# A change to a kernel

A Trainium2 kernel in raw Bass. Each change is traced through the code before it is run; then its result is given, and at the end why.

## The inputs

From the reference program:

~~~python
D_MODEL = 2048
BATCH = 1
SEQ = 256
DEPTH = 1
RET_HEADS = 8
RET_DK = 128
RET_DV = 256
RET_CHUNK = 128
ROPE_BASE = 10000.0
SWA_Q_HEADS = 16
SWA_KV_HEADS = 4
SWA_HEAD_DIM = 64
SWA_WINDOW = 128
SWA_BLOCK = 128
D_FF = 5632
CONV_WIDTH = 3
RMS_EPS = 1e-6
RET_QK_W = RET_HEADS * RET_DK
RET_V_W = RET_HEADS * RET_DV
SWA_Q_W = SWA_Q_HEADS * SWA_HEAD_DIM
SWA_KV_W = SWA_KV_HEADS * SWA_HEAD_DIM
IN_WIDTHS = (RET_QK_W, RET_QK_W, RET_V_W, RET_V_W, SWA_Q_W, SWA_KV_W, SWA_KV_W, D_MODEL, D_MODEL)
IN_WIDTH = sum(IN_WIDTHS)
IN_SPLITS = tuple(int(s) for s in np.cumsum(IN_WIDTHS)[:-1])
kernel_name = "hybrid_retention_swa_sink_convffn"
_drawn_inputs = setup_inputs
def setup_inputs(seed: int = 0) -> dict:
    key = jax.random.key(seed)
    ks = jax.random.split(key, 16)
    f = jnp.float32
    L = DEPTH
    def nrm(k, shape, scale):
        return jax.random.normal(k, shape, f) * scale
    return {
        "x": jax.random.normal(ks[0], (BATCH, SEQ, D_MODEL), f),
        "g_pre_mix": 1.0 + nrm(ks[1], (L, D_MODEL), 0.02),
        "w_in": nrm(ks[2], (L, D_MODEL, IN_WIDTH), D_MODEL ** -0.5),
        "w_ret_o": nrm(ks[3], (L, RET_V_W, D_MODEL), RET_V_W ** -0.5),
        "w_swa_o": nrm(ks[4], (L, SWA_Q_W, D_MODEL), SWA_Q_W ** -0.5),
        "w_out": nrm(ks[5], (L, D_MODEL, D_MODEL), D_MODEL ** -0.5),
        "swa_sinks": nrm(ks[6], (L, SWA_Q_HEADS), 0.5),
        "g_post_mix": 1.0 + nrm(ks[7], (L, D_MODEL), 0.02),
        "g_pre_ffn": 1.0 + nrm(ks[8], (L, D_MODEL), 0.02),
        "w_up": nrm(ks[9], (L, D_MODEL, 2 * D_FF), D_MODEL ** -0.5),
        "conv_w": nrm(ks[10], (L, CONV_WIDTH, 2 * D_FF), CONV_WIDTH ** -0.5),
        "conv_b": nrm(ks[11], (L, 2 * D_FF), 0.01),
        "w_down": nrm(ks[12], (L, D_FF, D_MODEL), D_FF ** -0.5),
        "g_post_ffn": 1.0 + nrm(ks[13], (L, D_MODEL), 0.02),
    }
def setup_inputs(seed=0):
    import zlib
    import numpy as np
    out = dict(_drawn_inputs(seed))
    spreads = {}
    factors = {'swa_sinks': 5.094,
     'g_post_mix': 3.433,
     'g_pre_ffn': 3.452,
     'conv_b': 6.883,
     'g_post_ffn': 4.806}
    for name, (base, spread) in spreads.items():
        noise = np.random.default_rng([zlib.crc32(name.encode()), seed]).standard_normal(out[name].shape)
        drawn = base * np.exp(spread * noise) if base else spread * noise
        out[name] = __import__('jax').numpy.asarray(drawn.astype(out[name].dtype))
    for name, factor in factors.items():
        out[name] = (out[name] * factor).astype(out[name].dtype)
    return out
~~~

## The kernel

This version passes the check below. Parts that the changes do not touch are left out, as marked.

~~~python
from contextlib import ExitStack
import numpy as np
import concourse.bass as bass
from concourse import mybir
ALU = mybir.AluOpType
ACT = mybir.ActivationFunctionType
AX = mybir.AxisListType
F32 = mybir.dt.float32
F32R = mybir.dt.float32r
I32 = mybir.dt.int32
P = 128
D_MODEL = 2048
SEQ = 256
TT = SEQ // P
KT = D_MODEL // P
RET_HEADS, RET_DK, RET_DV = 8, 128, 256
SWA_HEADS, SWA_KV, SWA_DH, WINDOW = 16, 4, 64, 128
D_FF = 5632
EPS = 1e-6
NB = 512
CHUNK = 2048
HALF = CHUNK // 2
RAW_SLOTS = 4
# ... lines 24 to 26 left out
RQ_AT = SV_AT + SWA_KV * SWA_DH
RK_AT = RQ_AT + RET_HEADS * RET_DK
RV_AT = RK_AT + RET_HEADS * RET_DK
SQ_AT = RV_AT + RET_HEADS * RET_DV
RG_AT = SQ_AT + SWA_HEADS * SWA_DH
GR_AT = RG_AT + RET_HEADS * RET_DV
GS_AT = GR_AT + D_MODEL
PROJ_W = GS_AT + D_MODEL
PROJ_BLOCKS = PROJ_W // NB
G_MERGE = PROJ_BLOCKS
# ... lines 37 to 39 left out
G_DOWN = G_UP + UP_GROUPS
DOWN_GROUPS = D_FF // (4 * P)
GROUPS = G_DOWN + DOWN_GROUPS
# ... lines 43 to 51 stand in the diff
def fill_bank(f):
    return 4 + f % 4
def build(nc, weights, x, g_pre, g_ffn, g_post_mix, g_post_ffn, sinks, conv, ident, decay, rope, band, out):
    with ExitStack() as ctx:
        base = (nc.sbuf_base + 31) // 32 * 32
        def place(name, shape, dt, at):
            return nc.alloc_sbuf_tensor_at(name, shape, dt, offset=base + at)
        def sem(name):
            return ctx.enter_context(nc.semaphore(name))
        RAW_AT = 0
        HI_AT = RAW_AT + RAW_SLOTS * CHUNK * 4
        LO_AT = HI_AT + HALF_SLOTS * HALF * 4
        XT_AT = LO_AT + HALF_SLOTS * HALF * 4
        NAT0_AT = XT_AT + KT * 2 * SEQ * 4
        NAT1_AT = NAT0_AT + PROJ_W * 4
        X_AT = NAT1_AT + PROJ_W * 4
        SMALL_AT = X_AT + TT * D_MODEL * 4
        raw = place("raw", [P, RAW_SLOTS, CHUNK], F32, RAW_AT)
        w_hi = place("w_hi", [P, HALF_SLOTS, HALF], F32R, HI_AT)
        w_lo = place("w_lo", [P, HALF_SLOTS, HALF], F32R, LO_AT)
        xt = place("xt", [P, KT, 2, SEQ], F32R, XT_AT)
        nat = place("nat", [P, TT, PROJ_W], F32, NAT0_AT)
        x_in = place("x_in", [P, TT, D_MODEL], F32, X_AT)
# ... lines 75 to 77 left out
        swa_qk = place("swa_qk", [P, 2, TT, P], F32, X_AT + 12288)
        swa_qk_t = place("swa_qk_t", [P, 2, SEQ], F32, X_AT + 14336)
# ... lines 80 to 86 left out
        gate_t = place("gate_t", [P, 2, TT, NB], F32, NAT0_AT + RQ_AT * 4)
        swa_xt = place("swa_xt", [P, 8, 2, SEQ], F32R, X_AT)
# ... lines 89 to 100 left out
        def tile(name, shape):
            at, size = small[0], 4 * int(np.prod(shape[1:]))
# ... lines 103 to 109 left out
        x_ss = tile("x_ss", [P, TT])
        x_rms = tile("x_rms", [P, TT])
        ret_ss = tile("ret_ss", [P, RET_HEADS, TT])
        ret_rms = tile("ret_rms", [P, RET_HEADS, TT])
# ... lines 114 to 125 left out
        x2_rms = tile("x2_rms", [P, TT])
        down_ss = tile("down_ss", [P, TT, 4])
        rs_v = tile("rs_v", [P, RET_HEADS * TT])
# ... lines 129 to 135 stand in the diff
        gain_mix_landed = sem("gain_mix_landed")
        gain_ffn_landed = sem("gain_ffn_landed")
        raw_landed = [sem(f"raw_landed{i}") for i in range(RAW_SLOTS)]
        hi_ready = sem("hi_ready")
        lo_ready = sem("lo_ready")
        weights_used = sem("weights_used")
        fill_done = sem("fill_done")
# ... lines 143 to 148 stand in the diff
        qk_rotated = sem("qk_rotated")
        swa_staged = sem("swa_staged")
        ret_t_done = sem("ret_t_done")
# ... lines 152 to 157 left out
        swa_t_copied = sem("swa_t_copied")
# ... lines 159 to 162 left out
        swa_pt_copied = sem("swa_pt_copied")
        swa_av_done = sem("swa_av_done")
        swa_out = sem("swa_out")
# ... lines 166 to 172 stand in the diff
        x2_ready = sem("x2_ready")
        x2_squared = sem("x2_squared")
        diag_ready = sem("diag_ready")
# ... lines 176 to 186 left out
        def pair(f):
            return ps[:, fill_bank(f), :].rearrange("p (q t) -> p q t", q=2)
        def mix_view(kt, n, part):
            at = (kt % 8) * 2 * SEQ
# ... lines 191 to 215 stand in the diff
                    sp.dma_start(raw[:, j, :], wv[bass.ds(g, 1), j].rearrange("a p n -> p (a n)"))\
                      .then_inc(raw_landed[j], 16)
            ov = out.rearrange("(t p) n -> p t n", p=P)
            for t in range(TT):
                for c in range(2):
                    cols = slice(c * 1024, (c + 1) * 1024)
                    sp.wait_ge(result, 2 * t + c + 1)
                    sp.dma_start(ov[:, t, cols], y_out[:, t, cols]).then_inc(stored, 16)
            sp.wait_ge(stored, 16 * 2 * TT)
        @block.gpsimd
        def _(pool):
            for k, (dst, src) in enumerate(((ident_sb, ident), (g_pre_sb, g_pre), (g_ffn_sb, g_ffn),
                                            (sinks_sb, sinks), (conv_sb, conv))):
                pool.dma_start(dst[:], src).then_inc(small_landed[k], 16)
            pool.wait_ge(fill_done, FILL_RET)
            pool.wait_ge(x_rms_ready, 1)
# ... lines 232 to 238 stand in the diff
                lo = qk[:, :, :, bass.ds(RET_DK * s, 64)]
                hi = qk[:, :, :, bass.ds(RET_DK * s + 64, 64)]
                for n, (half, table) in enumerate(((lo, 0), (hi, 1), (lo, 1), (hi, 0))):
                    last = pool.tensor_tensor(rot_tmp[:, n], half, rope_sb[:, table], ALU.mult)
                last.then_inc(pool_order, 1)
                pool.wait_ge(pool_order, s + 1)
# ... lines 245 to 253 stand in the diff
            def heads(i, first):
                for u in range(2):
                    s = 2 * i + u
                    if not (first and u == 0):
# ... lines 258 to 266 stand in the diff
            pool.wait_ge(ret_gated, 4)
            pool.dma_start(nat[:, :, RG_AT:GR_AT], x.rearrange("(t p) n -> p t n", p=P))\
                .then_inc(x_again_landed, 16)
            pool.wait_ge(weights_used, H_OUT)
            pool.dma_start(gain_mix[:], g_post_mix).then_inc(gain_mix_landed, 16)
            pool.wait_ge(fill_done, FILL_H2 + 8)
            pool.dma_start(gain_ffn[:], g_post_ffn).then_inc(gain_ffn_landed, 16)
# ... lines 274 to 281 stand in the diff
                                     raw[:, k // 2, (k % 2) * HALF:(k % 2 + 1) * HALF],
                                     ACT.Copy).then_inc(hi_ready, 1)
            def high(f, scale=1.0, gain=None):
                act.wait_ge(fill_done, f + 1)
                if gain is None:
                    nc.scalar.activation(fill_target(f, 0), pair(f), ACT.Copy, scale=scale)\
                        .then_inc(fill_hi, 1)
                    return
                kt = 2 * (f % 8) if f < FILL_H2 else 2 * (f - FILL_H2)
                for q in range(2):
                    last = nc.scalar.activation(fill_target(f, 0)[:, q, :], pair(f)[:, q, :], ACT.Copy,
                                                scale=gain[:, kt + q:kt + q + 1])
                last.then_inc(fill_hi, 1)
            def evict(m, bank):
                act.wait_ge(weights_used, 8 * m + 8)
                for t in range(TT):
                    last = nc.scalar.activation(nat[:, t, bass.ds(NB * m, NB)], ps[:, bank + t, :],
                                                ACT.Copy, scale=x_rms[:, t:t + 1])
                last.then_inc(z_free, 1)
            act.wait_ge(small_landed[1], 16)
# ... lines 302 to 307 stand in the diff
                for u in range(2):
                    for k in range(8):
                        split_hi(2 * i + 1 + u, k)
                        if k == 3:
                            evict(2 * i + u, 2 * u)
            with act.Fori(0, 4) as i:
                for u in range(2):
                    s = 2 * i + u
                    for k in range(8):
                        split_hi(2 * i + 11 + u, k)
                        if k == 3:
                            evict(2 * i + 10 + u, 2 * u)
                            act.wait_ge(ret_t_done, s + 1)
# ... lines 321 to 328 stand in the diff
                                for t, cols in ((0, slice(0, P)), (1, slice(P, 3 * P))):
                                    j = 2 * a + t
                                    nc.scalar.activation(swa_p[:, a, cols], swa_p[:, a, cols], ACT.Exp,
                                                         bias=swa_neg[:, j:j + 1], scale=SWA_DH ** -0.5,
                                                         accum_out=swa_sum[:, j:j + 1])
                            nc.scalar.activation(swa_se[:], swa_sd[:], ACT.Exp).then_inc(swa_exp, 1)
                        if k == 6:
                            act.wait_ge(ret_av_done, s + 1)
                            for t in range(TT):
                                nc.scalar.activation(qk_t[:, t, :], ps[:, 4, t * RET_DV:(t + 1) * RET_DV],
                                                     ACT.Square, accum_out=ret_ss[:, bass.ds(s, 1), t])
                            nc.scalar.activation(nat[:, :, bass.ds(RV_AT + RET_DV * s, RET_DV)],
                                                 ps[:, 4, :].rearrange("p (t v) -> p t v", t=TT),
                                                 ACT.Copy).then_inc(ret_out, 1)
                        if k == 7:
                            act.wait_ge(swa_pt_done, s + 1)
# ... lines 345 to 362 stand in the diff
                    if n == 0:
                        if k == 3:
                            evict(PROJ_BLOCKS - 1, 0)
                            act.wait_ge(weights_used, H_MERGE)
# ... lines 367 to 377 stand in the diff
            def squares(half, done_at, dst, banks, ss, signal):
                act.wait_ge(weights_used, done_at)
                for b, bank in enumerate(banks):
                    nb = 2 * half + b
                    for t in range(TT):
                        nc.scalar.activation(dst(t, nb), ps[:, bank + t, :], ACT.Square,
                                             accum_out=ss[:, t, nb:nb + 1]).then_inc(signal, 1)
            def mixed_out(t, nb):
                return nat[:, t, GS_AT + NB * nb:GS_AT + NB * (nb + 1)]
            for p_ in range(2):
                for k in range(16):
# ... lines 389 to 391 left out
                    if p_ == 1 and k == 3:
                        act.wait_ge(mixed_ready, 4)
# ... lines 394 to 397 left out
            for t in range(TT):
                act.wait_ge(x2_ready, t + 1)
                nc.scalar.activation(nat[:, t, GS_AT:PROJ_W], x2[:, t, :], ACT.Square,
                                     accum_out=x2_ss[:, t:t + 1]).then_inc(x2_squared, 1)
# ... lines 402 to 411 left out
            def up_group_out(i, k, bank):
                if k == 3:
                    act.wait_ge(weights_used, H_UP + 8 * i + 8)
                    nc.scalar.activation(up_lo[:], ps[:, bank:bank + 4, SEQ:2 * SEQ], ACT.Copy)\
                        .then_inc(up_low, 1)
                if k == 4:
# ... lines 418 to 422 left out
                    last.then_inc(tap0, 1)
# ... lines 424 to 458 left out
            for nb in range(4):
                act.wait_ge(weights_used, H_DOWN + 80 + 2 * nb + 2)
                for t in range(TT):
                    nc.scalar.activation(y_out[:, t, nb * NB:(nb + 1) * NB], ps[:, 2 * nb + t, :], ACT.Square,
                                         accum_out=down_ss[:, t, nb:nb + 1]).then_inc(down_squared, 1)
        @block.vector
        def _(dve):
            chain = [0]
            def link(ins):
                ins.then_inc(order, 1)
                chain[0] = chain[0] + 1
                dve.wait_ge(order, chain[0])
            def split_lo(g, k):
                dve.wait_ge(hi_ready, 8 * g + k + 1)
                nc.vector.tensor_tensor(w_lo[:, k % HALF_SLOTS, :],
                                        raw[:, k // 2, (k % 2) * HALF:(k % 2 + 1) * HALF],
                                        w_hi[:, k % HALF_SLOTS, :].bitcast(F32), ALU.subtract)\
                    .then_inc(lo_ready, 1)
            def low(f, scale=1.0, gain=None):
                dve.wait_ge(fill_hi, f + 1)
                hi = fill_target(f, 0).bitcast(F32)
                if gain is None:
                    nc.vector.scalar_tensor_tensor(out=fill_target(f, 1), in0=pair(f), scalar=scale, in1=hi,
                                                   op0=ALU.mult, op1=ALU.subtract).then_inc(fill_lo, 1)
                    return
                kt = 2 * (f % 8) if f < FILL_H2 else 2 * (f - FILL_H2)
                for q in range(2):
                    last = nc.vector.scalar_tensor_tensor(
                        out=fill_target(f, 1)[:, q, :], in0=pair(f)[:, q, :],
                        scalar=gain[:, kt + q:kt + q + 1], in1=hi[:, q, :],
                        op0=ALU.mult, op1=ALU.subtract)
                last.then_inc(fill_lo, 1)
            def rsqrt(y, ss, n, width):
                v, t = rs_v[:, 0:n], rs_t[:, 0:n]
                link(nc.vector.tensor_scalar(v, ss, 1.0 / width, EPS, ALU.mult, ALU.add))
                link(nc.vector.tensor_scalar(y.bitcast(I32), v.bitcast(I32), -0.5, RSQRT_MAGIC,
                                             ALU.mult, ALU.add))
                for _ in range(3):
                    link(nc.vector.tensor_tensor(t, y, y, ALU.mult))
                    link(nc.vector.tensor_tensor(t, t, v, ALU.mult))
                    link(nc.vector.tensor_scalar(t, t, -0.5, 1.5, ALU.mult, ALU.add))
                    link(nc.vector.tensor_tensor(y, y, t, ALU.mult))
            dve.wait_ge(small_landed[1], 16)
# ... lines 502 to 515 stand in the diff
                for k in range(8):
                    split_lo(g, k)
            dve.wait_ge(tables_landed[0], 16)
# ... lines 519 to 521 left out
            start = chain[0]
            with dve.Fori(0, 4) as i:
                for u in range(2):
# ... lines 525 to 555 left out
                    for a in range(2):
                        for t in range(TT):
                            j = 2 * a + t
                            last = nc.vector.tensor_scalar(
                                nat[:, t, bass.ds(SQ_AT + P * s + SWA_DH * a, SWA_DH)],
                                ps[:, 6, SWA_DH * j:SWA_DH * (j + 1)], swa_rden[:, j:j + 1], None, ALU.mult)
                    last.then_inc(swa_out, 1)
            chain[0] = start + 8 * LINKS
            dve.wait_ge(ret_out, RET_HEADS)
# ... lines 565 to 598 stand in the diff
                for k in range(12):
                    split_lo(G_MERGE + (12 * n + k) // 8, (12 * n + k) % 8)
                    if n == 0:
# ... lines 602 to 619 stand in the diff
                    for t in range(TT):
                        dve.wait_ge(out_squared, 4 * half + 2 * b + t + 1)
                        nc.vector.tensor_tensor(nat[:, t, GS_AT + NB * nb:GS_AT + NB * (nb + 1)],
                                                ps[:, bank + t, :], gain_mix[:, NB * nb:NB * (nb + 1)],
                                                ALU.mult).then_inc(out_scaled, 1)
            for p_ in range(2):
                for k in range(16):
# ... lines 627 to 633 stand in the diff
                        dve.wait_ge(gain_mix_landed, 16)
                        scale_out(0, (2, 4))
            for k in range(4):
                split_lo(G_UP, k)
            scale_out(1, (0, 6))
            link(nc.vector.tensor_reduce(tot_ss[:], out_ss[:], AX.X, ALU.add))
# ... lines 640 to 642 left out
            for t in range(TT):
                nc.vector.scalar_tensor_tensor(out=x2[:, t, :], in0=nat[:, t, GS_AT:PROJ_W],
                                               scalar=out_rms[:, t:t + 1], in1=nat[:, t, RG_AT:GR_AT],
                                               op0=ALU.mult, op1=ALU.add).then_inc(x2_ready, 1)
            dve.wait_ge(x2_squared, 2)
            rsqrt(x2_rms[:], x2_ss[:], TT, D_MODEL)
            for t in range(TT):
                last = nc.vector.tensor_scalar(diag[:, t, :], ident_sb[:], x2_rms[:, t:t + 1], None, ALU.mult)
            last.then_inc(diag_ready, 1)
# ... lines 652 to 662 left out
            def up_group_out(i, k, bank):
                if k == 3:
                    dve.wait_ge(up_low, i + 1)
                    nc.vector.tensor_tensor(up_pad[:, :, 2:SEQ + 2], ps[:, bank:bank + 4, 0:SEQ], up_lo[:],
                                            ALU.add).then_inc(up_free, 1)
                if k == 5:
# ... lines 669 to 677 left out
                    last.then_inc(taps, 1)
                if k == 7:
                    dve.wait_ge(gelu, i + 1)
                    nc.vector.tensor_tensor(y_t[:, bass.ds(2 * i, 2), :], conv_o[:, 0:2, :], gelu_o[:],
                                            ALU.mult).then_inc(y_ready, 1)
# ... lines 683 to 723 left out
            for t in range(TT):
                for c in range(2):
                    cols = slice(c * 1024, (c + 1) * 1024)
                    nc.vector.scalar_tensor_tensor(out=y_out[:, t, cols], in0=y_out[:, t, cols],
                                                   scalar=out_rms[:, t:t + 1], in1=x2[:, t, cols],
                                                   op0=ALU.mult, op1=ALU.add).then_inc(result, 1)
        @block.tensor
        def _(pe):
            mm = nc.tensor.matmul
            def products(h, k, left, bank, first, last, wait=None):
                if wait is not None:
                    pe.wait_ge(*wait)
                pe.wait_ge(lo_ready, h + 1)
                hi, lo = w_hi[:, k % HALF_SLOTS, :], w_lo[:, k % HALF_SLOTS, :]
                for q in range(2):
                    cols = slice(q * NB, (q + 1) * NB)
                    for t in range(TT):
                        o = ps[:, bank + t, :]
                        mm(o, left(q, 0, t), hi[:, cols], start=first and q == 0, stop=False,
                           skip_group_check=True)
                        mm(o, left(q, 0, t), lo[:, cols], start=False, stop=False, skip_group_check=True)
                        ins = mm(o, left(q, 1, t), hi[:, cols], start=False, stop=last and q == 1,
                                 skip_group_check=True)
                ins.then_inc(weights_used, 1)
            def from_xt(kt0):
                return lambda q, part, t: xt[:, kt0 + q, part, t * P:(t + 1) * P]
            def fill(f, source, diagonal=None):
                if f >= 4:
                    pe.wait_ge(fill_lo, f - 3)
                for q in range(2):
                    for t in range(TT):
                        o = ps[:, fill_bank(f), q * SEQ + t * P:q * SEQ + (t + 1) * P]
                        if diagonal is None:
                            ins = nc.tensor.transpose(o, source(q, t), ident_sb[:])
                        else:
# ... lines 759 to 766 stand in the diff
            for k in range(8):
                if k < 7:
                    fill_x(k + 1)
                products(k, k, from_xt(2 * k), 0, k == 0, k == 7, wait=(fill_lo, k + 1))
            def projection(m, k, bank):
                wait = (z_free, m) if k == 0 else None
                products(8 * m + k, k, from_xt(2 * k), bank, k == 0, k == 7, wait=wait)
            with pe.Fori(0, 5) as i:
# ... lines 775 to 781 stand in the diff
                        at = w * SEQ + t * P
# ... lines 783 to 789 stand in the diff
                ins.then_inc(swa_t_done, 1)
            def scores(s):
                pe.wait_ge(ret_t_copied, s + 1)
                mm(ps[:, 6, 0:SEQ], qk_t[:, 1, 0:P], qk_t[:, 0, :], start=True, stop=True)
                mm(ps[:, 6, SEQ:3 * P], qk_t[:, 1, P:SEQ], qk_t[:, 0, P:SEQ], start=True, stop=True)\
                    .then_inc(ret_s_done, 1)
                pe.wait_ge(swa_t_copied, s + 1)
                for a in range(2):
                    rows = slice(64 * a, 64 * a + 64)
# ... lines 799 to 810 left out
            def window_transposes(s):
                pe.wait_ge(swa_exp, s + 1)
                for a in range(2):
                    for j in range(3):
                        cols = slice(j * P, (j + 1) * P)
                        ins = nc.tensor.transpose(ps[:, 7 - 2 * a, cols], swa_p[:, a, cols], ident_sb[:])
                ins.then_inc(swa_pt_done, 1)
            def window_out(s, kv):
                pe.wait_ge(swa_pt_copied, s + 1)
                v = [nat[:, t, bass.ds(SV_AT + SWA_DH * kv, SWA_DH)] for t in range(TT)]
                for a in range(2):
                    o = [ps[:, 6, SWA_DH * (2 * a + t):SWA_DH * (2 * a + t + 1)] for t in range(TT)]
# ... lines 823 to 826 left out
            with pe.Fori(0, 4) as i:
                for u in range(2):
# ... lines 829 to 835 stand in the diff
                            retention_out(s)
                        if k == 4:
                            window_transposes(s)
# ... lines 839 to 886 stand in the diff
                    kt0 = 4 * group + 2 * e
# ... lines 888 to 897 stand in the diff
                             lambda q, part, t: mix_view(kt0 + q, 1, part)[:, 0, t * P:(t + 1) * P],
                             banks[b], group == 0 and e == 0, group == 3 and e == 1,
                             wait=(fill_lo, FILL_MIX + kt0 // 2 + 1) if p_ == 0 else None)
            def up_half(i, k, bank):
                if k == 0 and not (isinstance(i, int) and i == 0):
# ... lines 903 to 905 left out
                kt0 = k % 4 * 4
                for q in range(4):
                    kt = kt0 + q
                    for f in range(2):
                        o = ps[:, bank + 2 * (k // 4) + f, :]
                        cols = slice(q * 2 * P + f * P, q * 2 * P + (f + 1) * P)
# ... lines 912 to 915 left out
                ins.then_inc(weights_used, 1)
# ... lines 917 to 921 left out
            for k in range(8):
# ... lines 923 to 925 left out
                if k < 4:
                    pe.wait_ge(fill_lo, FILL_H2 + 2 * k + 2)
# ... lines 928 to 950 left out
def _tables():
# ... lines 952 to 961 left out
    q, k = np.arange(P)[:, None], np.arange(P)[None, :]
    same = np.where(k <= q, 0.0, MASKED)
    before = np.where(k > q, 0.0, MASKED)
    band = np.concatenate([same, before, same], axis=1).astype(np.float32)
    return np.eye(P, dtype=np.float32), decay, rope, band
def _weight_stream(w_in, w_ret_o, w_swa_o, w_out, w_up, w_down):
    def blocks(w):
        k, n = w.shape
# ... lines 970 to 976 stand in the diff
    parts.append(up.transpose(4, 3, 0, 2, 1, 5))
    down = w_down.reshape(DOWN_GROUPS, 4, P, 4, NB)
    parts.append(down.transpose(0, 3, 2, 1, 4))
    return np.concatenate([a.reshape(-1, P, CHUNK) for a in parts], axis=0)
def kernel(x, g_pre_mix, w_in, w_ret_o, w_swa_o, w_out, swa_sinks, g_post_mix,
# ... lines 982 to 1006 left out
~~~

## The check

Each version is built for the chip and then run in the instruction-level simulator with its race detector on. The run must end, and the outputs must be finite and agree with the reference within bounds. A version can fail by a data race, a semaphore race, a deadlock, NaN or inf, wrong values, a read of memory that it has not written, or a refusal by the build. The simulator fills memory that was never written with NaN and refuses most reads of bytes that still belong to an earlier tile.

## Change 1, to the kernel above

~~~diff
--- before.py
+++ after.py
@@ -43,9 +43,9 @@
 H_MERGE, H_OUT, H_UP, H_DOWN = (8 * g for g in (G_MERGE, G_OUT, G_UP, G_DOWN))
 FF_TILES = D_FF // P
 FILL_H = 0
-FILL_RET = FILL_H + KT // 2
-FILL_SWA = FILL_RET + KT // 2
-FILL_MIX = FILL_SWA + 4
+FILL_SWA = FILL_H + KT // 2
+FILL_RET = FILL_SWA + 4
+FILL_MIX = FILL_RET + KT // 2
 FILL_H2 = FILL_MIX + KT // 2
 MASKED = -3.0e38
 RSQRT_MAGIC = float(0x5F3759DF)
@@ -129,7 +129,8 @@
         rs_t = tile("rs_t", [P, RET_HEADS * TT])
         diag = place("diag", [P, TT, P], F32, NAT0_AT + RG_AT * 4 - 2048)
         ps = ctx.enter_context(nc.psum_tensor("ps", [P, 8, NB], F32))
-        x_landed = [sem(f"x_landed{i}") for i in range(4)]
+        x_landed = [sem(f"x_landed{i}") for i in range(8)]
+        first_landed = [sem(f"first_landed{i}") for i in range(8)]
         small_landed = [sem(f"small_landed{i}") for i in range(5)]
         tables_landed = [sem(f"tables_landed{i}") for i in range(3)]
         x_again_landed = sem("x_again_landed")
@@ -143,6 +144,7 @@
         fill_hi = sem("fill_hi")
         fill_lo = sem("fill_lo")
         order = sem("order")
+        x_squared = sem("x_squared")
         x_rms_ready = sem("x_rms_ready")
         z_free = sem("z_free")
         pool_order = sem("pool_order")
@@ -166,7 +168,7 @@
         gate_tanh = sem("gate_tanh")
         ret_gated = sem("ret_gated")
         swa_gate_tanh = sem("swa_gate_tanh")
-        ret_merged = sem("ret_merged")
+        swa_merged = sem("swa_merged")
         mixed_ready = sem("mixed_ready")
         out_squared = sem("out_squared")
         out_scaled = sem("out_scaled")
@@ -191,25 +193,21 @@
             v = mix_t[:, kt // 8, at:at + n * 2 * SEQ].rearrange("p (q l t) -> p q l t", q=n, l=2)
             return v[:, :, part, :]
         def fill_target(f, part):
-            if f < FILL_SWA:
-                b = (f % 8) * 2
-                return xt[:, b:b + 2, part, :]
-            if f < FILL_MIX:
-                b = (f - FILL_SWA) * 2
-                return swa_xt[:, b:b + 2, part, :]
-            if f < FILL_H2:
+            if FILL_MIX <= f < FILL_H2:
                 return mix_view((f - FILL_MIX) * 2, 2, part)
-            b = (f - FILL_H2) * 2
-            return xt[:, b:b + 2, part, :]
+            target, start = ((xt, FILL_H) if f < FILL_SWA else (swa_xt, FILL_SWA) if f < FILL_RET
+                             else (xt, FILL_RET) if f < FILL_MIX else (xt, FILL_H2))
+            b = (f - start) * 2
+            return target[:, b:b + 2, part, :]
         block = ctx.enter_context(nc.Block())
         @block.sync
         def _(sp):
             xv = x.rearrange("(t p) n -> p t n", p=P)
             wv = weights.rearrange("(g j) p n -> g j p n", j=RAW_SLOTS)
-            for j in range(RAW_SLOTS):
-                cols = slice(j * NB, (j + 1) * NB)
-                sp.dma_start(x_in[:, :, cols], xv[:, :, cols]).then_inc(x_landed[j], 16)
-                sp.dma_start(raw[:, j, :], wv[0, j]).then_inc(raw_landed[j], 16)
+            for k in range(8):
+                cols, part = slice(2 * P * k, 2 * P * (k + 1)), slice(k % 2 * HALF, (k % 2 + 1) * HALF)
+                sp.dma_start(x_in[:, :, cols], xv[:, :, cols]).then_inc(x_landed[k], 16)
+                sp.dma_start(raw[:, k // 2, part], wv[0, k // 2][:, part]).then_inc(first_landed[k], 16)
             with sp.Fori(1, GROUPS) as g:
                 for j in range(RAW_SLOTS):
                     sp.wait_ge(lo_ready, 8 * g + 2 * j - 6)
@@ -232,7 +230,7 @@
             for k, (dst, src) in enumerate(((decay_sb, decay), (rope_sb, rope), (band_sb, band))):
                 pool.dma_start(dst[:], src).then_inc(tables_landed[k], 16)
             pool.wait_ge(tables_landed[1], 16)
-            pool.wait_ge(z_free, 12)
+            pool.wait_ge(z_free, 6)
             qk = nat[:, :, RQ_AT:RV_AT].rearrange("p t (w c) -> p w t c", w=2)
             step = [0]
             def rotate(s):
@@ -245,9 +243,9 @@
                 pool.tensor_tensor(qk_rot[:, :, :, 0:64], rot_tmp[:, 0], rot_tmp[:, 1], ALU.subtract)
                 pool.tensor_tensor(qk_rot[:, :, :, 64:128], rot_tmp[:, 2], rot_tmp[:, 3], ALU.add)\
                     .then_inc(qk_rotated, 1)
-            def stage(s, kv):
-                pool.tensor_copy(swa_qk[:, 0], nat[:, :, bass.ds(SQ_AT + P * s, P)])
-                for a in range(2):
+            def stage(s, kv, with_k):
+                last = pool.tensor_copy(swa_qk[:, 0], nat[:, :, bass.ds(SQ_AT + P * s, P)])
+                for a in range(2 * with_k):
                     last = pool.tensor_copy(swa_qk[:, 1, :, 64 * a:64 * a + 64],
                                             nat[:, :, bass.ds(SK_AT + SWA_DH * kv, SWA_DH)])
                 last.then_inc(swa_staged, 1)
@@ -258,9 +256,11 @@
                         pool.wait_ge(ret_t_done, s)
                         pool.wait_ge(qk_rotated, s)
                     rotate(s)
+                    if first:
+                        pool.wait_ge(z_free, 11 + u)
                     if not (first and u == 0):
                         pool.wait_ge(swa_t_done, s)
-                    stage(s, i)
+                    stage(s, i, u == 0)
             heads(0, True)
             with pool.Fori(1, 4) as i:
                 heads(i, False)
@@ -274,8 +274,10 @@
         @block.scalar
         def _(act):
             def split_hi(g, k):
-                if k % 2 == 0:
-                    act.wait_ge(raw_landed[k // 2], 16 * (g + 1))
+                if isinstance(g, int) and g == 0:
+                    act.wait_ge(first_landed[k], 16)
+                elif k % 2 == 0:
+                    act.wait_ge(raw_landed[k // 2], 16 * g)
                 if not (isinstance(g, int) and 8 * g + k < HALF_SLOTS):
                     act.wait_ge(weights_used, 8 * g + k - (HALF_SLOTS - 1))
                 nc.scalar.activation(w_hi[:, k % HALF_SLOTS, :],
@@ -302,6 +304,8 @@
             for k in range(8):
                 high(FILL_H + k, gain=g_pre_sb)
                 split_hi(0, k)
+            nc.scalar.activation(nat[:, 1, GS_AT:PROJ_W], x_in[:, 1, :], ACT.Square,
+                                 accum_out=x_ss[:, 1:2]).then_inc(x_squared, 1)
             nc.scalar.activation(swa_se[:, 0:1], g_pre_sb[:, 0:1], ACT.Copy).then_inc(z_free, 1)
             act.wait_ge(x_rms_ready, 1)
             with act.Fori(0, 5) as i:
@@ -321,8 +325,9 @@
                             nc.scalar.activation(qk_t[:], ps[:, 4, :].rearrange("p (w t) -> p w t", w=2),
                                                  ACT.Copy).then_inc(ret_t_copied, 1)
                             act.wait_ge(swa_t_done, s + 1)
-                            nc.scalar.activation(swa_qk_t[:], ps[:, 5, :].rearrange("p (w t) -> p w t", w=2),
-                                                 ACT.Copy).then_inc(swa_t_copied, 1)
+                            new = SEQ * (2 - u)
+                            nc.scalar.activation(swa_qk_t[:].rearrange("p w t -> p (w t)")[:, 0:new],
+                                                 ps[:, 5, 0:new], ACT.Copy).then_inc(swa_t_copied, 1)
                         if k == 4:
                             act.wait_ge(swa_max, s + 1)
                             for a in range(2):
@@ -345,18 +350,19 @@
                             for a in range(2):
                                 last = nc.scalar.activation(swa_pt[:, a, :], ps[:, 7 - 2 * a, 0:3 * P], ACT.Copy)
                             last.then_inc(swa_pt_copied, 1)
-            with act.Fori(0, 2) as i:
-                for u in range(2):
-                    j = 2 * i + u
-                    for k in range(8):
-                        split_hi(2 * i + 19 + u, k)
-                        if k == 3:
-                            evict(2 * i + 18 + u, 2 * u)
-                            act.wait_ge(z_free, j + 17)
-                            nc.scalar.activation(gate_t[:, u], nat[:, :, bass.ds(RG_AT + NB * j, NB)],
-                                                 ACT.Tanh, scale=0.5).then_inc(gate_tanh, 1)
-                            gr = nat[:, :, bass.ds(GR_AT + NB * j, NB)]
-                            nc.scalar.activation(gr, gr, ACT.Tanh, scale=0.5)
+            for j in range(4):
+                for k in range(8):
+                    split_hi(19 + j, k)
+                    if k == 3:
+                        evict(18 + j, 2 * (j % 2))
+                        high(FILL_SWA + j)
+                    if k == 4:
+                        act.wait_ge(z_free, j + 17)
+                        nc.scalar.activation(gate_t[:, j % 2], nat[:, :, RG_AT + NB * j:RG_AT + NB * (j + 1)],
+                                             ACT.Tanh, scale=0.5).then_inc(gate_tanh, 1)
+                    if k == 5:
+                        gr = nat[:, :, GR_AT + NB * j:GR_AT + NB * (j + 1)]
+                        nc.scalar.activation(gr, gr, ACT.Tanh, scale=0.5)
             for n in range(4):
                 for k in range(12):
                     split_hi(G_MERGE + (12 * n + k) // 8, (12 * n + k) % 8)
@@ -367,11 +373,9 @@
                         if 3 <= k <= 6:
                             high(FILL_RET + 2 * (k - 3))
                             high(FILL_RET + 2 * (k - 3) + 1)
-                        if 7 <= k <= 10:
-                            high(FILL_SWA + k - 7)
                     elif k in (5, 6):
                         high(FILL_MIX + 2 * (n - 1) + k - 5, scale=0.5)
-                    if k == 8:
+                    if k == 6:
                         act.wait_ge(z_free, PROJ_BLOCKS + 1)
                         gs = nat[:, :, GS_AT + NB * n:GS_AT + NB * (n + 1)]
                         nc.scalar.activation(gs, gs, ACT.Tanh, scale=0.5).then_inc(swa_gate_tanh, 1)
@@ -502,14 +506,10 @@
             for k in range(8):
                 low(FILL_H + k, gain=g_pre_sb)
                 split_lo(0, k)
-                if k == 3:
-                    for j in range(4):
-                        dve.wait_ge(x_landed[j], 16)
-                if k in (4, 5):
-                    t = k - 4
-                    link(nc.vector.tensor_tensor_reduce(
-                        out=nat[:, t, GS_AT:PROJ_W], in0=x_in[:, t, :], in1=x_in[:, t, :], scale=1.0,
-                        scalar=0.0, op0=ALU.mult, op1=ALU.add, accum_out=x_ss[:, t:t + 1]))
+            link(nc.vector.tensor_tensor_reduce(
+                out=nat[:, 0, GS_AT:PROJ_W], in0=x_in[:, 0, :], in1=x_in[:, 0, :], scale=1.0,
+                scalar=0.0, op0=ALU.mult, op1=ALU.add, accum_out=x_ss[:, 0:1]))
+            dve.wait_ge(x_squared, 1)
             rsqrt(x_rms[:], x_ss[:], TT, D_MODEL)
             nc.vector.tensor_copy(x_ss[:], x_rms[:]).then_inc(x_rms_ready, 1)
             with dve.Fori(1, 11) as g:
@@ -565,34 +565,39 @@
             rr = ret_rms[:].rearrange("p h t -> p (h t)")
             rsqrt(rr, ret_ss[:].rearrange("p h t -> p (h t)"), RET_HEADS * TT, RET_DV)
             link(nc.vector.tensor_scalar(rr, rr, 0.5, None, ALU.mult))
-            start = chain[0]
-            with dve.Fori(0, 2) as i:
-                for u in range(2):
-                    j = 2 * i + u
-                    chain[0] = 2 * i + (start + u)
-                    for k in range(8):
-                        split_lo(2 * i + 19 + u, k)
-                        if k == 4:
-                            dve.wait_ge(gate_tanh, j + 1)
-                            rg = nat[:, :, bass.ds(RG_AT + NB * j, NB)]
-                            link(nc.vector.scalar_tensor_tensor(out=rg, in0=gate_t[:, u], scalar=1.0, in1=rg,
-                                                                op0=ALU.add, op1=ALU.mult))
-                        if k == 6:
-                            for a in range(2):
-                                for t in range(TT):
-                                    ret = nat[:, t, bass.ds(RV_AT + NB * j + RET_DV * a, RET_DV)]
-                                    last = nc.vector.scalar_tensor_tensor(
-                                        out=ret, in0=ret, scalar=ret_rms[:, bass.ds(2 * j + a, 1), t],
-                                        in1=nat[:, t, bass.ds(RG_AT + NB * j + RET_DV * a, RET_DV)],
-                                        op0=ALU.mult, op1=ALU.mult)
-                            last.then_inc(ret_gated, 1)
-            chain[0] = start + 4
+            for j in range(4):
+                for k in range(8):
+                    split_lo(19 + j, k)
+                    if k == 3:
+                        low(FILL_SWA + j)
+                    if k == 4:
+                        dve.wait_ge(gate_tanh, j + 1)
+                        rg = nat[:, :, RG_AT + NB * j:RG_AT + NB * (j + 1)]
+                        link(nc.vector.scalar_tensor_tensor(out=rg, in0=gate_t[:, j % 2], scalar=1.0, in1=rg,
+                                                            op0=ALU.add, op1=ALU.mult))
+                    if k == 6:
+                        for a in range(2):
+                            for t in range(TT):
+                                at = NB * j + RET_DV * a
+                                ret = nat[:, t, RV_AT + at:RV_AT + at + RET_DV]
+                                last = nc.vector.scalar_tensor_tensor(
+                                    out=ret, in0=ret, scalar=ret_rms[:, 2 * j + a, t:t + 1],
+                                    in1=nat[:, t, RG_AT + at:RG_AT + at + RET_DV],
+                                    op0=ALU.mult, op1=ALU.mult)
+                        last.then_inc(ret_gated, 1)
+            def gates(n):
+                return (nat[:, :, GR_AT + NB * n:GR_AT + NB * (n + 1)],
+                        nat[:, :, GS_AT + NB * n:GS_AT + NB * (n + 1)])
             def merge_swa(n):
+                dve.wait_ge(weights_used, H_MERGE + 12 * n + 4)
+                dve.wait_ge(swa_gate_tanh, n + 1)
+                gs = gates(n)[1]
+                nc.vector.scalar_tensor_tensor(out=gs, in0=gs, scalar=1.0, in1=ps[:, 2:4, :],
+                                               op0=ALU.add, op1=ALU.mult).then_inc(swa_merged, 1)
+            def merge_ret(n):
                 dve.wait_ge(weights_used, H_MERGE + 12 * n + 12)
-                dve.wait_ge(swa_gate_tanh, n + 1)
-                gs = nat[:, :, GS_AT + NB * n:GS_AT + NB * (n + 1)]
-                gr = nat[:, :, GR_AT + NB * n:GR_AT + NB * (n + 1)]
-                link(nc.vector.scalar_tensor_tensor(out=gs, in0=gs, scalar=1.0, in1=ps[:, 0:2, :],
+                gr, gs = gates(n)
+                link(nc.vector.scalar_tensor_tensor(out=gr, in0=gr, scalar=1.0, in1=ps[:, 0:2, :],
                                                     op0=ALU.add, op1=ALU.mult))
                 nc.vector.tensor_tensor(gr, gr, gs, ALU.add).then_inc(mixed_ready, 1)
             for n in range(4):
@@ -602,18 +607,13 @@
                         if 3 <= k <= 6:
                             low(FILL_RET + 2 * (k - 3))
                             low(FILL_RET + 2 * (k - 3) + 1)
-                        if 7 <= k <= 10:
-                            low(FILL_SWA + k - 7)
                     else:
                         if k == 3:
-                            merge_swa(n - 1)
+                            merge_ret(n - 1)
                         if k in (5, 6):
                             low(FILL_MIX + 2 * (n - 1) + k - 5, scale=0.5)
-                dve.wait_ge(weights_used, H_MERGE + 12 * n + 8)
-                gr = nat[:, :, GR_AT + NB * n:GR_AT + NB * (n + 1)]
-                link(nc.vector.scalar_tensor_tensor(out=gr, in0=gr, scalar=1.0, in1=ps[:, 2:4, :],
-                                                    op0=ALU.add, op1=ALU.mult))
-                nc.vector.tensor_copy(rs_t[:, 0:1], rs_v[:, 0:1]).then_inc(ret_merged, 1)
+                    if k == 8:
+                        merge_swa(n)
             def scale_out(half, banks):
                 for b, bank in enumerate(banks):
                     nb = 2 * half + b
@@ -627,7 +627,7 @@
                     split_lo(G_OUT + 2 * p_ + k // 8, k % 8)
                     if p_ == 0:
                         if k == 3:
-                            merge_swa(3)
+                            merge_ret(3)
                         if k in (5, 6):
                             low(FILL_MIX + 6 + k - 5, scale=0.5)
                     elif k == 5:
@@ -759,8 +759,7 @@
                             ins = mm(o, source(q, t), diagonal[:, t, :], start=True, stop=True)
                 ins.then_inc(fill_done, 1)
             def fill_x(b):
-                if b % 2 == 0:
-                    pe.wait_ge(x_landed[b // 2], 16)
+                pe.wait_ge(x_landed[b], 16)
                 fill(FILL_H + b, lambda q, t: x_in[:, t, (2 * b + q) * P:(2 * b + q + 1) * P])
             pe.wait_ge(small_landed[0], 16)
             fill_x(0)
@@ -775,7 +774,7 @@
                 for u in range(2):
                     for k in range(8):
                         projection(2 * i + 1 + u, k, 2 * (1 - u))
-            def transposes(s):
+            def transposes(s, with_k):
                 pe.wait_ge(qk_rotated, s + 1)
                 for w in range(2):
                     for t in range(TT):
@@ -783,7 +782,7 @@
                         ins = nc.tensor.transpose(ps[:, 4, at:at + P], qk_rot[:, w, t, :], ident_sb[:])
                 ins.then_inc(ret_t_done, 1)
                 pe.wait_ge(swa_staged, s + 1)
-                for w in range(2):
+                for w in range(1 + with_k):
                     for t in range(TT):
                         at = w * SEQ + t * P
                         ins = nc.tensor.transpose(ps[:, 5, at:at + P], swa_qk[:, w, t, :], ident_sb[:])
@@ -829,7 +828,7 @@
                     s = 2 * i + u
                     for k in range(8):
                         if k == 0:
-                            transposes(s)
+                            transposes(s, u == 0)
                         if k == 1:
                             scores(s)
                         if k == 3:
@@ -839,48 +838,38 @@
                         if k == 5:
                             window_out(s, i)
                         projection(2 * i + 11 + u, k, 2 * (1 - u))
-            with pe.Fori(0, 2) as i:
-                for u in range(2):
-                    for k in range(8):
-                        projection(2 * i + 19 + u, k, 2 * (1 - u))
             def fill_heads(f):
-                at = RV_AT + (f - FILL_RET) * 2 * P if f < FILL_SWA else SQ_AT + (f - FILL_SWA) * 2 * P
+                at = RV_AT + (f - FILL_RET) * 2 * P if f >= FILL_RET else SQ_AT + (f - FILL_SWA) * 2 * P
                 fill(f, lambda q, t: nat[:, t, at + q * P:at + (q + 1) * P])
+            pe.wait_ge(swa_out, SWA_HEADS // 2)
+            for j in range(4):
+                for k in range(8):
+                    if k == 0:
+                        fill_heads(FILL_SWA + j)
+                    projection(19 + j, k, 2 * (1 - j % 2))
             def fill_mix(f):
                 at = GR_AT + (f - FILL_MIX) * 2 * P
                 pe.wait_ge(mixed_ready, (f - FILL_MIX) // 2 + 1)
                 fill(f, lambda q, t: nat[:, t, at + q * P:at + (q + 1) * P])
             pe.wait_ge(ret_gated, 4)
-            pe.wait_ge(swa_out, SWA_HEADS // 2)
             for n in range(4):
                 for k in range(12):
-                    if n == 0:
-                        if k < 4:
-                            fill_heads(FILL_RET + 2 * k)
-                            fill_heads(FILL_RET + 2 * k + 1)
-                        elif k < 8:
-                            fill_heads(FILL_SWA + k - 4)
-                    elif k in (2, 3):
+                    if n == 0 and k < 4:
+                        fill_heads(FILL_RET + 2 * k)
+                        fill_heads(FILL_RET + 2 * k + 1)
+                    if n > 0 and k in (2, 3):
                         fill_mix(FILL_MIX + 2 * (n - 1) + k - 2)
                     if k == 0:
-                        if n == 0:
-                            pe.wait_ge(z_free, PROJ_BLOCKS)
-                        else:
-                            pe.wait_ge(ret_merged, n)
-                    if k == 8:
-                        if n == 0:
-                            pe.wait_ge(z_free, PROJ_BLOCKS + 1)
-                        else:
-                            pe.wait_ge(mixed_ready, n)
+                        pe.wait_ge(*((z_free, PROJ_BLOCKS) if n == 0 else (swa_merged, n)))
+                    if k == 4:
+                        pe.wait_ge(*((z_free, PROJ_BLOCKS + 1) if n == 0 else (mixed_ready, n)))
                     h = H_MERGE + 12 * n + k
-                    if k < 8:
-                        products(h, k, from_xt(2 * k), 2, k == 0, k == 7,
-                                 wait=(fill_lo, FILL_RET + k + 1) if n == 0 else None)
+                    if k < 4:
+                        products(h, k, lambda q, part, t: swa_xt[:, 2 * k + q, part, t * P:(t + 1) * P],
+                                 2, k == 0, k == 3, wait=(fill_lo, FILL_SWA + k + 1) if n == 0 else None)
                     else:
-                        kt0 = 2 * (k - 8)
-                        products(h, k, lambda q, part, t: swa_xt[:, kt0 + q, part, t * P:(t + 1) * P], 0,
-                                 k == 8, k == 11,
-                                 wait=(fill_lo, FILL_SWA + k - 8 + 1) if n == 0 else None)
+                        products(h, k, from_xt(2 * (k - 4)), 0, k == 4, k == 11,
+                                 wait=(fill_lo, FILL_RET + k - 4 + 1) if n == 0 else None)
             for p_, banks in enumerate(((2, 4), (0, 6))):
                 for k in range(16):
                     group, b, e = k // 4, k // 2 % 2, k % 2
@@ -888,10 +877,7 @@
                     if p_ == 0 and k in (2, 3):
                         fill_mix(FILL_MIX + 6 + k - 2)
                     if k == 0:
-                        if p_ == 0:
-                            pe.wait_ge(ret_merged, 4)
-                        else:
-                            pe.wait_ge(mixed_ready, 4)
+                        pe.wait_ge(*((swa_merged, 4) if p_ == 0 else (mixed_ready, 4)))
                     if k == 2:
                         pe.wait_ge(fill_lo, FILL_MIX + 6 + 2 * p_)
                     products(H_OUT + 16 * p_ + k, k,
@@ -970,7 +956,7 @@
         return w.reshape(k // (4 * P), 4, P, n // NB, NB).transpose(3, 0, 2, 1, 4)
     order = [14, 0, 1, 2, 3, 4, 5, 6, 7, 12, 13, 8, 9, 10, 11, 15, 16, 17, 18, 19, 20, 21, 22]
     parts = [blocks(w_in)[order]]
-    parts.append(np.concatenate([blocks(w_ret_o), blocks(w_swa_o)], axis=1))
+    parts.append(np.concatenate([blocks(w_swa_o), blocks(w_ret_o)], axis=1))
     o = blocks(w_out)
     parts.append(o.reshape(2, 2, *o.shape[1:]).transpose(0, 2, 1, 3, 4, 5))
     up = w_up.reshape(2, 8, P, 2, UP_GROUPS, 256)
~~~

### Trace

1. The hunks in order.
 - Constants: FILL_SWA 16→8, FILL_RET 8→12; FILL_MIX stays 20 and FILL_H2 stays 28.
 - Semaphores: `x_landed` becomes 8, `first_landed` (8) and `x_squared` are new, and `ret_merged` becomes `swa_merged`.
 - `fill_target`: new ranges for `xt` and `swa_xt`.
 - sync: `x_in` and the first `raw` group load in eight pieces.
 - gpsimd: `z_free` wait 12→6, `stage` gains `with_k`, and waits 11+u are added.
 - scalar: `split_hi` waits, a Square for row tile 1, a partial bank 5 copy, the gate loop unrolled with `high(FILL_SWA + j)`, and merge positions.
 - vector: one reduce, an unrolled loop with `low`, and a split merge.
 - tensor: `fill_x`, `transposes`, SWA fills inside projections 19 to 22, and merge order (bank 2 for SWA, bank 0 for retention).
 - `_weight_stream`: `w_swa_o` before `w_ret_o`.

2. Constants first. `FILL_SWA = FILL_H + KT // 2` is 8, `FILL_RET = FILL_SWA + 4` is 12, and `FILL_MIX` is 12+8 = 20. `fill_target` covers f = 0..7 in `xt`, 8..11 in `swa_xt` with b = 0..6, 12..19 in `xt` with b = 0..14, 20..27 in the mix tile and 28..35 in `xt`. All indices fit. Every user of the two moved names must be revisited, unchanged lines included.

3. Input loads. Piece k covers x columns 256k to 256k+255, and `fill_x(b)` reads exactly these after `x_landed[b]`. `first_landed[k]` covers half k%2 of raw slot k//2, which is the slice `split_hi(0, k)` reads. Later groups wait `16 * g`; group 1 is now the first increment of `raw_landed`, so 16 is right. The overwrite of slot j at g = 1 waits `lo_ready` 2+2j, meaning both halves are consumed. This agrees.

4. Do the sums of squares read x before it has landed, now that the four DVE waits on `x_landed` are removed? `low(7)` waits `fill_hi` 8, which `high(7)` raises after `fill_done` 8, and the PE raised that after all eight `x_landed` waits. ScalarE's Square also follows `high(7)`. The destinations are different rows of `nat`, t = 0 and t = 1. `dve.wait_ge(x_squared, 1)` orders `x_ss[:, 1:2]` before `rsqrt`.

5. gpsimd. An unchanged line above the hunk reads `pool.wait_ge(fill_done, FILL_RET)`. It precedes the `tables_landed` DMAs, `rotate` and `stage`. It used to ask for 8, all the x fills; it now asks for 12. Can `fill_done` reach 12 at that point?

6. The only printed increment is `ins.then_inc(fill_done, 1)` in `fill`, one per call. The PE calls `fill_x(0)` and then `fill_x(k + 1)` for k = 0..6, giving 8. `with pe.Fori(0, 5)` holds only projections 1 to 10. The following `pe.Fori(0, 4)` begins at s = 0, k = 0 with `transposes`, whose first line is `pe.wait_ge(qk_rotated, s + 1)`. `qk_rotated` rises only in gpsimd's `rotate`, after the `fill_done` wait. The ninth fill, `fill_heads(FILL_SWA + 0)`, comes after that loop and after `pe.wait_ge(swa_out, SWA_HEADS // 2)`. Thus `fill_done` is 8 when the PE stops at `qk_rotated` ≥ 1, and gpsimd stops at `fill_done` ≥ 12.

7. Could another engine break the cycle? VectorE does `dve.wait_ge(tables_landed[0], 16)` before its retention loop, and that DMA is issued by gpsimd behind the same wait. ScalarE runs projections 0 to 9 and `evict(10)`, then stops at `act.wait_ge(ret_t_done, s + 1)`, which the PE raises in `transposes`. None of them increments `fill_done`. The diff lists the gpsimd hunk starting at the table loop, below this line, and no hunk touches the line itself. The cycle is closed: gpsimd needs fill 12, fill 9 needs the PE beyond `transposes(0)`, and that needs gpsimd.

8. The remaining gpsimd waits. With the order list, block 14 is m = 0, RQ and RK are m = 1..4, and SQ is m = 9, 10. One initial `z_free` increment makes the value m+2 after `evict(m)`. So 6 means m = 4 is out, which `rotate` needs; 11 means m = 9, for s = 0..3; and 12 means m = 10, for s = 4..7, waited on at u = 1 of the first trip. These are correct, had gpsimd reached them.

9. Keys staged once per pair. With 16 query heads and 4 KV heads, steps 2i and 2i+1 share `kv = i`. At u = 1 the PE writes only `ps[:, 5, 0:256]` and ScalarE copies `new = 256` columns, so `swa_qk_t[:, 1]` keeps step 2i's keys. The `window_transposes` scratch in bank 5 is not copied over them. Right for all four pairs.

10. SWA fills during projections. Fills 8..11 use banks 4..7 and projections 19..22 use banks 2 and 0. Fill 8 waits `fill_lo` 5, already met. `swa_out` ≥ 8 comes first, so reads of `ps[:, 6]` are over. `swa_xt` covers 16384 bytes at `X_AT`, over `x_in`, `swa_qk` and `swa_qk_t`; the PE's own transposes and scores precede those fills. The tiles placed at lines 75 to 77 are left out, so that overlay is not fully decidable.

11. Gates. RG is m = 11..14 and GR m = 15..18, so `z_free` j+17 covers m = 15+j, and RG lies earlier. `gate_t` fills 8192 bytes at RQ in row tile 0, exactly RQ and RK there, whose last rotation is already consumed. Alternation by j % 2 is guarded on ScalarE by nothing new: at j = 2 the slot is rewritten after `evict(20)` and `high(10)`. `high(10)` waits fill 11, and the projections before it need `lo_ready` values that VectorE raises after its gate read at j = 0.

12. Merge. SWA takes k = 0..3 in bank 2 and retention k = 4..11 in bank 0, matching the concatenation with `w_swa_o` first. `merge_swa(n)` waits 12n+4 and `merge_ret(n)` 12n+12. Bank 2 reuse waits `swa_merged`, and bank 0 reuse waits `mixed_ready`. The first use waits `z_free` 23 for `evict(21)` on bank 2 and 24 for `evict(22)` on bank 0. The `merge_ret` read of `gs` after `merge_swa` has a `link` and several VectorE operations between them.

13. Weighing. The new merge, gate and staging logic holds up where printed. The deciding fault is a stale use of a renumbered constant: `pool.wait_ge(fill_done, FILL_RET)` now needs 12 with only 8 fills possible before gpsimd works. It is independent of schedule and is met before any retention step. The forecast is a hang with PE, ScalarE, VectorE and gpsimd all waiting.

Verdict before the run: it deadlocks (chance of passing: 2 in 100).

### Result

The version deadlocked.

~~~text
DeadlockException: Deadlock detected!
simulate(): machine quiescent with 23 timeline(s) still parked — deadlock:
  core 0 I-1672: parked on SemWait { wait: SyncWait { sync_type: semaphore, id: 121, ant_name: Some("tables_landed0"), wait_mode: sem_ge_imm, wait_value: Some(16), wait_reg: None }, receive_overhead_ns: 11 }
  core 0 I-180: parked on SemWait { wait: SyncWait { sync_type: semaphore, id: 134, ant_name: Some("fill_done"), wait_mode: sem_ge_imm, wait_value: Some(12), wait_reg: None }, receive_overhead_ns: 8 }
  core 0 I-3320: parked on SemWait { wait: SyncWait { sync_type: semaphore, id: 142, ant_name: Some("qk_rotated"), wait_mode: sem_ge_reg, wait_value: None, wait_reg: Some("PE_tmp_3317") }, receive_overhead_ns: 29 }
  core 0 I-526: parked on SemWait { wait: SyncWait { sync_type: semaphore, id: 144, ant_name: Some("ret_t_done"), wait_mode: sem_ge_reg, wait_value: None, wait_reg: Some("Activation_tmp_523") }, receive_overhead_ns: 8 }
[cut]
~~~

## Trying a fix

Steps 5 to 7 found this fault. `fill_done` parked at 12 is gpsimd at `pool.wait_ge(fill_done, FILL_RET)`; `qk_rotated` is the PE in `transposes`, `tables_landed0` VectorE, and `ret_t_done` ScalarE. The eight x fills now end at `FILL_SWA`, so the wait must name that constant.

~~~diff
--- before.py
+++ after.py
@@ -226,5 +226,5 @@
                                             (sinks_sb, sinks), (conv_sb, conv))):
                 pool.dma_start(dst[:], src).then_inc(small_landed[k], 16)
-            pool.wait_ge(fill_done, FILL_RET)
+            pool.wait_ge(fill_done, FILL_SWA)
             pool.wait_ge(x_rms_ready, 1)
             for k, (dst, src) in enumerate(((decay_sb, decay), (rope_sb, rope), (band_sb, band))):
~~~

Eight calls of `fill_x` bring `fill_done` to 8 before the PE needs gpsimd, so the tables load and `rotate` can run. The wait still covers every PE read of `x_in`, and `x_rms_ready` covers both squares. The later fills, gates and merges recount without a cycle. What remains is a fault hidden behind the hang: the earlier `rotate` or the earlier `swa_xt` fills could meet a tile placed by a left-out line. A pass is likelier. Chance of passing: 85 in 100.

The patched version passed the check.

The pass confirms the cause: with the wait at `FILL_SWA`, which is 8, the run ends with outputs in bounds; the patched version was not run on a chip. The patch cures the fault and adds no order, since the wait asks for the eight x fills as it did before the change. It gives up no part of the change. Its other hunks passed together; none was tested alone.

## Why change 1 failed

A wait must be reachable by increments that do not depend on it. The rule is in the code, where the PE's ninth fill lies behind work that gpsimd has yet to do. Before the change `FILL_RET` was FILL_H + KT // 2 = 8, exactly the number of x fills, which protected the line. A chip would hang as well (not run): the Trainium skill's page on debugging hangs lists unsatisfiable semaphore waits as a cause.

The trace in hindsight. The forecast was right, and by the real cause. Steps 5 and 6 decided it, and step 7's stops agree with the message. Step 10 left the overlay of lines 75 to 77 open and said so. The patched version keeps the code that steps 3, 4 and 8 to 12 examined, so its pass agrees with their conclusions under the simulator; it settles nothing about the chip.

To carry over. When numbered positions in a counted sequence are reordered, recheck every wait that uses one of the moved names, unchanged lines included, and count the increments possible before that wait.
